# A change to a kernel

A Trainium2 kernel in Tile. Each change is traced through the code before it is run; then its result is given, and at the end why.

## The inputs

From the reference program:

~~~python
D_MODEL = 1024
BATCH = 1
SEQ = 256
DEPTH = 1
N_HEADS = 8
HEAD_DIM = 64
ATTN_WIDTH = N_HEADS * HEAD_DIM
MOBA_BLOCK = 256
MOBA_TOPK = 3
Q_CHUNK = 64
ROPE_THETA = 500000.0
ROT_DIM = HEAD_DIM // 4
CONV_GROUPS = 8
CONV_WIDTH = 512
CONV_K = 3
D_FF = 2816
FFN_CONV_K = 3
GATE_WIDTH = 2 * D_MODEL
IN_WIDTH = 3 * ATTN_WIDTH + 3 * CONV_WIDTH + GATE_WIDTH
DEEPNORM_ALPHA = (2.0 * DEPTH) ** 0.25
DEEPNORM_BETA = (8.0 * DEPTH) ** -0.25
LN_EPS = 1e-5
kernel_name = "hybrid_moba_shortconv_convffn_deepnorm"
_drawn_inputs = setup_inputs
def setup_inputs(seed: int = 0) -> dict:
    key = jax.random.key(seed)
    ks = jax.random.split(key, 16)
    f32 = jnp.float32
    nrm = lambda k, shape, s: jax.random.normal(k, shape, f32) * s
    return {
        "x": jax.random.normal(ks[0], (BATCH, SEQ, D_MODEL), f32),
        "positions": jnp.broadcast_to(jnp.arange(SEQ, dtype=jnp.int32), (BATCH, SEQ)),
        "w_in": nrm(ks[1], (DEPTH, D_MODEL, IN_WIDTH), D_MODEL ** -0.5),
        "b_gate": nrm(ks[2], (DEPTH, GATE_WIDTH), 0.1),
        "w_attn_out": nrm(ks[3], (DEPTH, ATTN_WIDTH, D_MODEL), ATTN_WIDTH ** -0.5),
        "conv_w_mix": nrm(ks[4], (DEPTH, CONV_K, CONV_WIDTH), CONV_K ** -0.5),
        "w_conv_out": nrm(ks[5], (DEPTH, CONV_WIDTH, D_MODEL), CONV_WIDTH ** -0.5),
        "w_o": nrm(ks[6], (DEPTH, D_MODEL, D_MODEL), DEEPNORM_BETA * D_MODEL ** -0.5),
        "ln1_g": 1.0 + nrm(ks[7], (DEPTH, D_MODEL), 0.02),
        "ln1_b": nrm(ks[8], (DEPTH, D_MODEL), 0.02),
        "w_up": nrm(ks[9], (DEPTH, D_MODEL, 2 * D_FF), D_MODEL ** -0.5),
        "conv_w_ffn": nrm(ks[10], (DEPTH, FFN_CONV_K, 2 * D_FF), FFN_CONV_K ** -0.5),
        "w_down": nrm(ks[11], (DEPTH, D_FF, D_MODEL), DEEPNORM_BETA * D_FF ** -0.5),
        "ln2_g": 1.0 + nrm(ks[12], (DEPTH, D_MODEL), 0.02),
        "ln2_b": nrm(ks[13], (DEPTH, D_MODEL), 0.02),
    }
def setup_inputs(seed=0):
    import zlib
    import numpy as np
    out = dict(_drawn_inputs(seed))
    spreads = {}
    factors = {'b_gate': 5.188, 'ln1_g': 2.749, 'ln1_b': 2.867, 'ln2_g': 2.891, 'ln2_b': 2.747}
    for name, (base, spread) in spreads.items():
        noise = np.random.default_rng([zlib.crc32(name.encode()), seed]).standard_normal(out[name].shape)
        drawn = base * np.exp(spread * noise) if base else spread * noise
        out[name] = __import__('jax').numpy.asarray(drawn.astype(out[name].dtype))
    for name, factor in factors.items():
        out[name] = (out[name] * factor).astype(out[name].dtype)
    return out
~~~

## The kernel

This version passes the check below. Parts that the changes do not touch are left out, as marked.

~~~python
import math
from contextlib import ExitStack
import concourse.bass as bass
import concourse.tile as tile
from concourse import mybir
from concourse._compat import with_exitstack
F32 = mybir.dt.float32
F32R = mybir.dt.float32r
BF16 = mybir.dt.bfloat16
I32 = mybir.dt.int32
AF = mybir.ActivationFunctionType
ALU = mybir.AluOpType
P = 128
S = 256
D = 1024
KT = D // P
H = 8
HD = 64
AW = 512
CW = 512
DFF = 2816
NP = DFF // P
ALPHA = 2.0 ** 0.25
EPS = 1e-5
SCALE = 1.0 / math.sqrt(HD)
NEG = -1e30
INV_FREQ = [1.0, 0.1939227432012558, 0.03760603070259094, 0.007292664609849453,
            0.0014142135623842478, 0.00027424818836152554, 5.318295734468848e-05,
            1.0313385246263351e-05]
TWO_PI = 6.283185307179586
PI_LO = 3.1415925
MAGIC = 12582912.0
def two_pi_parts(n, bits):
    parts, rest = [], TWO_PI
    for _ in range(n):
        e = math.floor(math.log2(rest))
        q = 2.0 ** (e - bits + 1)
        c = math.floor(rest / q) * q
        parts.append(c)
        rest -= c
    parts.append(rest)
    return parts
CHUNK = 1024
PIECES = {c: (0, 512, 1024) for c in (1, 3)}
ACT_ISSUES = ((1, 0), (1, 512))
OFF_V, OFF_B, OFF_C, OFF_H, OFF_G = 2 * AW, 3 * AW, 3 * AW + CW, 3 * AW + 2 * CW, 3 * AW + 3 * CW
TAIL = 8
GATES = ((0, 0), (1, 0), (0, 1), (1, 1))
GROUPS = NP // 2
def ffn_order():
    order = []
    for c in range(1, GROUPS):
        order.append(("u", c))
        if c in DOWN_AFTER:
            order.append(("d", DOWN_AFTER.index(c)))
    done = sum(kind == "d" for kind, _ in order)
    return order + [("d", d) for d in range(done, GROUPS)]
DOWN_AFTER = (3, 5, 7, 9)
FFN_ORDER = ffn_order()
def plan():
    chunks, units, first = [], [], {}
    def chunk(*us):
        for k, n, blocks in us:
            assert k * n in (S, CHUNK)
            chunks.append([len(units)])
            units.append((len(units), 0, k, n, blocks))
    def mark(name):
        first[name] = len(units)
    def cols(w, c0):
        chunk(*[(8, P, [(w, 0, 8, c0 + u * P, c0 + (u + 1) * P)]) for u in range(2)])
    def rows(w, k):
        chunk(*[(1, D, [(w, k + u, k + u + 1, 0, D)]) for u in range(2)])
    mark("qk")
    for k in range(KT):
        chunk((1, S, [("xT", k, k + 1, 0, S)]), (2, 512, [("w_in", k, k + 1, 0, 1024)]))
    def wide(w, c0):
        for half in range(2):
            chunk(*[(2, 512, [(w, k, k + 2, c0, c0 + 512)]) for k in (4 * half, 4 * half + 2)])
    for off in (OFF_B, OFF_H, OFF_C, OFF_V):
        mark(off)
        wide("w_in", off)
    for i, (branch, half) in enumerate(GATES):
        mark(("g", i))
        wide("w_in", OFF_G + branch * D + half * 512)
    for nm in ("co", "ao"):
        for half in range(2):
            mark((nm, half))
            chunk(*[(2, 512, [(nm, k, k + 2, half * 512, half * 512 + 512)]) for k in (0, 2)])
    mark("wo")
    for k in range(0, 8, 2):
        rows("w_o", k)
    for kind, c in [("u", 0)] + FFN_ORDER:
        mark((kind, c))
        if kind == "d":
            rows("w_dn", 2 * c)
            continue
        for half in range(2):
            chunk(*[(2, 512, [("w_up", k, k + 1, c0, c0 + 256)
                              for k in (4 * half + 2 * u, 4 * half + 2 * u + 1)
                              for c0 in (256 * c, DFF + 256 * c)]) for u in range(2)])
    return chunks, units, first
def transfers(chunks, units):
    out, at = [], 0
    for c, us in enumerate(chunks):
        end = units[us[-1]][1] + units[us[-1]][2] * units[us[-1]][3]
        cuts = PIECES.get(c, (0, end))
        assert cuts[-1] == end
        out.append([])
        for a, b in zip(cuts, cuts[1:]):
            out[c].append((a, b, at))
            at += P * (b - a)
    return out
@with_exitstack
def layer_kernel(ctx: ExitStack, tc: tile.TileContext, x, wpack, cpack, b_gate, ln1_g, ln1_b, ln2_g, ln2_b, out):
    nc = tc.nc
    cst = ctx.enter_context(tc.tile_pool(name="cst", bufs=1))
    big = ctx.enter_context(tc.tile_pool(name="big", bufs=1))
    wp = ctx.enter_context(tc.tile_pool(name="wp", bufs=1))
    tmp = ctx.enter_context(tc.tile_pool(name="tmp", bufs=1))
    psum = ctx.enter_context(tc.tile_pool(name="psum", bufs=4, space=bass.MemoryType.PSUM))
    single = ExitStack()
    ps_pool = single.enter_context(tc.tile_pool(name="ps", bufs=4, space=bass.MemoryType.PSUM))
    ctx.enter_context(tc.manual_schedule())
    def acc_bank(name):
        return psum.tile([P, 512], F32, tag="acc", name=name)
    def ps_bank(name):
        return ps_pool.tile([P, 512], F32, tag="ps", name=name)
    def scratch(shape, name, bufs=None, tag="scr"):
        return tmp.tile(shape, F32, tag=tag, name=name, bufs=bufs or 5)
    RAW_BUFS, HL_BUFS, PR_BUFS = 6, 9, 4
    TURN = nc.sync
    chunks, plan_units, U = plan()
    blocks = transfers(chunks, plan_units)
    units = [dict(chunk=c, off=off, shape=(k, n), h=None, l=None) for c, off, k, n, _ in plan_units]
    raws = []
    TN = {}
    HOMES = {U["wo"]: ("xT", 0, 2), U["wo"] + 1: ("xT", 1, 2), U["u", 0] + 3: ("e8", 0, 1)}
    def issue_dma(c):
        while len(raws) <= c and len(raws) < len(chunks):
            i = len(raws)
            if i < U[OFF_B] and i % 2 == 0:
                t = scratch([P, S], f"x{i // 2}")
            else:
                t = wp.tile([P, CHUNK], F32, tag="raw", name=f"raw{i}", bufs=RAW_BUFS)
            raws.append(t)
            for a, b, off in blocks[i]:
                queue = nc.scalar if (i, a) in ACT_ISSUES else nc.sync
                queue.dma_start(t[:, a:b], wpack[off:off + P * (b - a)].rearrange("(p n) -> p n", p=P))
    def order_for(u):
        c = u + RAW_BUFS - 1
        issue_dma(max(c, min(2 * c - u, U[OFF_B] - 1)) if u < U[OFF_B] else c)
    def alloc(u, part, tag):
        k, n = units[u]["shape"]
        home = HOMES.get(u)
        if home:
            tag, i, count = home
            if (tag, "w") not in TN:
                TN[tag, "w"] = big.tile([P, 2 * count, CHUNK], F32R, tag=tag, name=f"w_{tag}")
            units[u][part] = TN[tag, "w"][:, 2 * i + (part == "l")].rearrange("p (k n) -> p k n", k=k)
            return
        units[u][part] = wp.tile([P, k, n], F32R, tag=tag, name=f"{tag}{u}", bufs=HL_BUFS)
        if u in SUMS:
            units[u]["+" + part] = ends_home(SUMS[u], part)
    SUMS = {U["d", GROUPS - TAIL // 2] + j: j for j in range(TAIL)}
    def ends_home(j, part):
        if j == 0:
            return tmp.tile([P, 512], F32R, tag="gb", name=f"end{part}", bufs=2)[:, 0:258]
        if "ends" not in TN:
            TN["ends"] = big.tile([P, TAIL - 1, 2, 272], F32R, tag="xT", name="ends")
        return TN["ends"][:, j - 1, int(part == "l"), 0:258]
    def split_start(u):
        order_for(u)
        alloc(u, "h", "wh")
        alloc(u, "l", "wl")
    def split_h(u):
        order_for(u)
        alloc(u, "h", "wh")
        nc.scalar.activation(units[u]["h"], raw_of(u), AF.Copy)
        if u in SUMS:
            j, end = SUMS[u], units[u]["+h"]
            nc.scalar.activation(scratch([P, 512], f"sum{j}"), raw_of(u)[:, 0, 512:1024], AF.Copy, accum_out=sums[:, j:j + 1])
            nc.scalar.activation(end[:, 0:256], raw_of(u)[:, 0, 768:1024], AF.Copy)
    def split_l(u):
        alloc(u, "l", "wl")
        nc.vector.tensor_tensor(units[u]["l"], raw_of(u), units[u]["h"].bitcast(F32), op=ALU.subtract)
        if u in SUMS:
            h, l, both = units[u]["+h"], units[u]["+l"], sums[:, SUMS[u]:SUMS[u] + 1].to_broadcast([P, 2])
            nc.vector.tensor_tensor(l[:, 0:256], raw_of(u)[:, 0, 768:1024], h[:, 0:256].bitcast(F32), op=ALU.subtract)
            nc.gpsimd.tensor_copy(h[:, 256:258], both)
            nc.gpsimd.tensor_tensor(l[:, 256:258], both, h[:, 256:258].bitcast(F32), op=ALU.subtract)
    def raw_of(u):
        un = units[u]
        k, n = un["shape"]
        return raws[un["chunk"]][:, un["off"]:un["off"] + k * n].rearrange("p (k n) -> p k n", k=k)
    def split_part(u, k0, k1, eng=None):
        un = units[u]
        hl_split(un["h"][:, k0:k1], un["l"][:, k0:k1], raw_of(u)[:, k0:k1], eng)
    def split(u, eng=None):
        if u < len(units) and units[u]["h"] is None:
            split_start(u)
            split_part(u, 0, units[u]["shape"][0], eng)
    def hl_split(h, l, src, eng=None):
        nc.scalar.activation(h, src, AF.Copy)
        (eng or nc.vector).tensor_tensor(l, src, h.bitcast(F32), op=ALU.subtract)
    ones = nc.const_aps.tensor(1.0, [P, P], BF16)
    sums = cst.tile([P, 64], F32, name="sums")
    mean = sums[:, TAIL + 2:TAIL + 6]
    ident = cst.tile([P, P], F32, name="ident")
    nc.gpsimd.memset(ident, 0.0)
    nc.gpsimd.affine_select(out=ident, in_=ident, compare_op=ALU.not_equal, fill=1.0, base=0,
                            pattern=[[-1, P]], channel_multiplier=1)
    issue_dma(3)
    warm = ps_bank("warm")
    def warm_up(n):
        for i in range(n):
            nc.tensor.matmul(warm[:, 0:P], ones, ones, start=True, stop=True)
    warm_up(32)
    mask = tmp.tile([P, 512], F32, tag="gb", name="mask", bufs=2)
    nc.gpsimd.memset(mask[:, 0:384], 0.0)
    nc.gpsimd.affine_select(out=mask[:, 256:384], in_=mask[:, 256:384], compare_op=ALU.is_ge, fill=NEG, base=0,
                            pattern=[[-1, P]], channel_multiplier=1)
    MASK = mask[:, 128:384]
    PCOL = [slice(0, 128), slice(128, 384)]
    neghalf = cst.tile([P, 1], F32, name="neghalf")
    nc.gpsimd.memset(neghalf, -0.5)
    neghalf2 = cst.tile([P, 1], F32, name="neghalf2")
    invf = cst.tile([P, 8], F32, name="invf")
    for i, f in enumerate(INV_FREQ):
        nc.gpsimd.memset(invf[:, i:i + 1], f)
    consts = cst.tile([P, 146], F32, name="consts")
    posi = consts[:, 144:146].bitcast(I32)
    xT = big.tile([P, KT, 2, S], F32R, tag="xT", name="xT")
    xh, xl = xT[:, :, 0], xT[:, :, 1]
    def w_ffn(tap, j):
        return consts[:, tap * 44 + j:tap * 44 + j + 1]
    def w_mix(tap, j):
        return consts[:, 132 + tap * 4 + j:133 + tap * 4 + j]
    cs = cst.tile([P, 2, 2, 8], F32, name="cs")
    RT = {}
    def rope_tables(step):
        if step == 0:
            posf = cst.tile([P, 2], F32, name="posf")
            nc.vector.tensor_copy(posf, posi)
            RT["a"] = cst.tile([P, 2, 8], F32, name="ang")
            nc.vector.tensor_tensor(RT["a"], posf[:, :, None].to_broadcast([P, 2, 8]),
                                    invf[:, None, :].to_broadcast([P, 2, 8]), op=ALU.mult)
            RT["n"] = cst.tile([P, 2, 2, 8], F32, name="nrev")
            RT["r"] = cst.tile([P, 2, 2, 8], F32, name="rrem")
# ... lines 249 to 254 left out
        elif step == 1:
            for f in range(2):
                nc.vector.scalar_tensor_tensor(r[:, f], n[:, f], -parts[0], ang, op0=ALU.mult, op1=ALU.add)
            for c in parts[1:3]:
                nc.vector.scalar_tensor_tensor(r, n, -c, r, op0=ALU.mult, op1=ALU.add)
        else:
            for c in parts[3:]:
                nc.vector.scalar_tensor_tensor(r, n, -c, r, op0=ALU.mult, op1=ALU.add)
# ... lines 263 to 265 left out
    def mm3(o, ah, al, bh, bl, start, stop):
        nc.tensor.matmul(o, ah, bh, start=start, stop=False)
        nc.tensor.matmul(o, ah, bl, start=False, stop=False)
        nc.tensor.matmul(o, al, bh, start=False, stop=stop)
    def unit_rows(u, k0, banks, ah, al, first, last, ts=(0, 1)):
        un = units[u]
        nk = un["shape"][0]
        for t in ts:
            for k in range(nk):
                mm3(banks[t], ah[:, k0 + k, t * P:(t + 1) * P], al[:, k0 + k, t * P:(t + 1) * P],
                    un["h"][:, k, :], un["l"][:, k, :], first and k == 0, last and k == nk - 1)
    def unit_cols(u, o, bh, bl, n0=0):
        un = units[u]
        nk = un["shape"][0]
        for k in range(nk):
            wh, wl = un["h"][:, k, n0:n0 + P], un["l"][:, k, n0:n0 + P]
            nc.tensor.matmul(o, wh, bh[:, k, :], start=k == 0, stop=False)
            nc.tensor.matmul(o, wh, bl[:, k, :], start=False, stop=False)
            nc.tensor.matmul(o, wl, bh[:, k, :], start=False, stop=k == nk - 1)
    def unit_cols_wide(u, bank, b):
        un = units[u]
        nk = un["h"].shape[1]
        for k in range(nk):
            nc.tensor.matmul(bank, un["h"][:, k, :], b[:, k].rearrange("p a s -> p (a s)"), start=k == 0, stop=False)
        for k in range(nk):
            nc.tensor.matmul(bank[:, 0:S], un["l"][:, k, :], b[:, k, 0], start=False, stop=k == nk - 1)
    LA = 4
    cur = {"u": 0}
    def ahead(u):
        for v in range(cur["u"], u + LA + 1):
            split(v)
        cur["u"] = max(cur["u"], u + LA + 1)
    QUADS = P // 32
    turned = ctx.enter_context(tc.tile_pool(name="turned", bufs=2, space=bass.MemoryType.DRAM))
    taps = [cst.tile([P, 2, S + 1], F32, name=f"tap{r}") for r in range(2)]
    second = tmp.tile([P, S + 1], F32, tag="z", name="second", bufs=1)
# ... lines 302 to 304 left out
    def rows_of(x):
        return x.rearrange("p (b i) -> p b i", i=32)
    def turn512(out, rows):
        nc.vector.transpose(out.rearrange("p q g i -> p g q i"), rows.rearrange("p (g q j) -> p g q j", g=4, j=32))
    qk = big.tile([P, 2, 2, AW], F32, tag="rows", name="qk")
    qks = big.tile([P, 2, QUADS, 2, 4, 32], F32, tag="x", name="qks")
    qkT = big.tile([P, 2, KT, S], F32R, tag="b16", name="qkT")
    vpt = big.tile([P, 3584], F32R, tag="c16", name="vpt")
    vp = vpt[:, 0:2048].rearrange("p (t g e d) -> p t g e d", t=2, g=4, e=4)
    PT = [vpt[:, 2048:3584].rearrange("p (a j n) -> p a j n", a=2, j=2)]
    aT = big.tile([P, 2, 4, S], F32R, tag="d8", name="aT")
    yT = big.tile([P, 2, 4, S], F32R, tag="e8", name="yT")
    def rope(t):
        xv = qk[:, t].rearrange("p a (h d) -> p (a h) d", d=HD)[:, :, 0:16].rearrange("p h (i f) -> p h i f", i=2)
        a = scratch([P, 16, 2, 8], f"ra{t}")
        b = scratch([P, 16, 2, 8], f"rb{t}")
        co = cs[:, 0, t][:, None, None, :].to_broadcast([P, 16, 2, 8])
        si = cs[:, 1, t][:, None, None, :].to_broadcast([P, 16, 2, 8])
        nc.vector.tensor_tensor(a, xv, co, op=ALU.mult)
        nc.vector.tensor_tensor(b, xv, si, op=ALU.mult)
        nc.vector.tensor_tensor(xv[:, :, 0, :], a[:, :, 0, :], b[:, :, 1, :], op=ALU.subtract)
        nc.vector.tensor_tensor(xv[:, :, 1, :], a[:, :, 1, :], b[:, :, 0, :], op=ALU.add)
    def qk_turn(t):
        for a in range(2):
            turn512(qks[:, t, :, a], qk[:, t, a])
    def qk_write(t):
        if t == 0:
            TN["qkd"] = turned.tile([P, 2, QUADS, 256], F32, tag="qk", name="qkd", bufs=1)
        for b in range(QUADS):
            nc.sync.dma_start(TN["qkd"].rearrange("(q j) t b r -> j t b q r", q=QUADS)[:, t, b],
                              qks[32 * b:32 * b + 32, t].rearrange("j q a g i -> j q (a g i)"))
    def qk_read():
        land = TN["qkl"] = big.tile([P, 2, QUADS, KT, 32], F32, tag="rows", name="qkl")
        nc.sync.dma_start(land.rearrange("p t b f i -> p (t b f i)"), TN["qkd"].rearrange("p t b r -> p (t b r)"))
    def qkl(n):
        return TN["qkl"].rearrange("p t b f i -> p f (t b) i")[:, 2 * n:2 * n + 2]
    def qk_part(a, n):
        return qkT[:, a, 2 * n:2 * n + 2, :].rearrange("p f (b i) -> p f b i", i=32)
    def qk_high(n):
        nc.scalar.activation(qk_part(0, n), qkl(n), AF.Copy)
    def qk_low(n):
        nc.vector.tensor_tensor(qk_part(1, n), qkl(n), qk_part(0, n).bitcast(F32), op=ALU.subtract)
    SB, SM, PR = {}, {}, {}
    def scores(ps):
        for p in ps:
            SB[p] = [ps_bank(f"s{p}_{j}") for j in range(2)]
        for p in ps:
            for t in range(2):
                n = (t + 1) * P
                if t == 0:
                    for a in range(2):
                        for j in range(2):
                            hs = slice(j * HD, (j + 1) * HD)
                            nc.tensor.matmul(SB[p][j][:, 0:256].rearrange("p (b n) -> p b n", b=2)[:, 0:2 - a],
                                             qkT[hs, a, p, 0:P], qkT[hs, 0:2 - a, 4 + p, 0:P], start=a == 0, stop=a == 1)
                    continue
                for a, b in ((0, 0), (0, 1), (1, 0)):
                    for j in range(2):
                        hs = slice(j * HD, (j + 1) * HD)
                        nc.tensor.matmul(SB[p][j][:, t * 256:t * 256 + n], qkT[hs, a, p, t * P:(t + 1) * P],
                                         qkT[hs, b, 4 + p, 0:n], start=a + b == 0, stop=a == 1)
    def low_scores(p):
        low = TN["sl", p] = scratch([P, 2, P], f"sl{p}")
        for j in range(2):
            nc.scalar.activation(low[:, j], SB[p][j][:, P:2 * P], AF.Copy)
        nc.gpsimd.affine_select(out=low, in_=low, compare_op=ALU.is_ge, fill=NEG, base=0, pattern=[[0, 2], [-1, P]],
                                channel_multiplier=1)
    def masked(p, t):
        if t == 0:
            SM[p] = (scratch([P, 2, 384], f"sm{p}", tag="pr", bufs=PR_BUFS),
                     tmp.tile([P, 16], F32, tag="st", name=f"st{p}", bufs=4))
        sm, st = SM[p]
        for j in range(2):
            nc.vector.tensor_tensor_reduce(
                out=sm[:, j, PCOL[t]], in0=SB[p][j][:, t * 256:t * 256 + P * (t + 1)], in1=MASK if t else TN["sl", p][:, j], scale=SCALE,
                scalar=-3.0e38, op0=ALU.add, op1=ALU.max, accum_out=st[:, 2 * t + j:2 * t + j + 1])
        if t == 1:
            nc.vector.tensor_scalar(st[:, 4:8], st[:, 0:4], -1.0, None, op0=ALU.mult)
    def exps(p):
        sm, st = SM[p]
        for t in range(2):
            for j in range(2):
                i = 2 * t + j
                nc.scalar.activation(sm[:, j, PCOL[t]], sm[:, j, PCOL[t]], AF.Exp, bias=st[:, 4 + i:5 + i],
                                     accum_out=st[:, 8 + i:9 + i])
        PR[p] = (sm, st)
    def normalize(p):
        pr, st = PR[p]
        for t in range(2):
            for j in range(2):
                i = 2 * t + j
                nc.scalar.activation(pr[:, j, PCOL[t]], pr[:, j, PCOL[t]], AF.Copy, scale=st[:, 12 + i:13 + i])
    def inverse(p):
        st = PR[p][1]
        nc.vector.reciprocal(st[:, 12:16], st[:, 8:12])
    def probs_turn(p):
        pr = PR[p][0]
        stg = scratch([P, QUADS, 6, 32], f"ps{p}", tag="ps", bufs=2)
        nc.vector.transpose(stg.rearrange("p q m i -> p m q i"),
                            pr.rearrange("p j n -> p (j n)").rearrange("p (m q i) -> p m q i", q=QUADS, i=32))
        TN["ps", p] = stg
    def probs_write(p):
        d = turned.tile([P, QUADS, 192], F32, tag="pt", name=f"pd{p}")
        TN["pd", p] = d
        nc.sync.dma_start(d, TN.pop(("ps", p)).rearrange("p q m i -> p q (m i)"))
    def probs_read(p):
        land = PR.pop(p)[0].rearrange("p j n -> p (j n)").rearrange("p (b m i) -> p b m i", b=QUADS, i=32)
        d = TN.pop(("pd", p))
        for q in range(QUADS):
            nc.sync.dma_start(land[32 * q:32 * q + 32].rearrange("j b m i -> j b (m i)"),
                              d.rearrange("(b j) q r -> j b q r", b=QUADS)[:, :, q])
        TN["pl", p] = land.rearrange("p b m i -> p m b i")
    def probs_part(p, a):
        return PT[p % 3][:, a].rearrange("p j (m b i) -> p (j m) b i", m=3, i=32)
    def probs_high(p):
        if 0 < p < 3:
            PT.append(big.tile([P, 2, 2, 384], F32R, tag=("x", "rows")[p - 1], name=f"PT{p}"))
        nc.scalar.activation(probs_part(p, 0), TN["pl", p], AF.Copy)
    def probs_low(p):
        nc.vector.tensor_tensor(probs_part(p, 1), TN.pop(("pl", p)), probs_part(p, 0).bitcast(F32), op=ALU.subtract)
    def attend(p):
        PR[p, "o"] = [ps_bank(f"av{p}_{j}") for j in range(2)]
        for j in range(2):
            b = PR[p, "o"][j]
            v = [vp[:, t, p, 2 * j:2 * j + 2].rearrange("p e d -> p (e d)") for t in range(2)]
            nc.tensor.matmul(b.rearrange("p (a q) -> p a q", a=2), v[0], PT[p % 3][:, :, j, 0:256], start=True, stop=False)
            nc.tensor.matmul(b.rearrange("p (a q) -> p a q", a=2)[:, :, 128:256], v[1], PT[p % 3][:, :, j, 256:384],
                             start=False, stop=True)
    def attend_act(p):
        PR[p, "c"] = scratch([P, 2, S], f"ac{p}")
        for j in range(2):
            hs, ls = slice(j * HD, (j + 1) * HD), slice((1 - j) * HD, (2 - j) * HD)
            nc.scalar.activation(PR[p, "c"][hs, 0], PR[p, "o"][j][hs, S:2 * S], AF.Copy)
            nc.scalar.activation(PR[p, "c"][hs, 1], PR[p, "o"][j][ls, 0:S], AF.Copy)
    def attend_dve(p):
        c = PR[p, "c"]
        for j in range(2):
            hs = slice(j * HD, (j + 1) * HD)
            nc.vector.tensor_tensor(c[hs, 0], PR[p, "o"][j][hs, 0:S], c[hs, 0], op=ALU.add)
        nc.gpsimd.tensor_tensor(c[:, 0], c[:, 0], c[:, 1], op=ALU.add)
    def attend_high(p):
        nc.scalar.activation(aT[:, 0, p, :], PR[p, "c"][:, 0], AF.Copy)
    def attend_low(p):
        nc.vector.tensor_tensor(aT[:, 1, p, :], PR.pop((p, "c"))[:, 0], aT[:, 0, p, :].bitcast(F32), op=ALU.subtract)
    tasks, ended, pending = [], {}, []
    QK_LATE = 3
    def task(name, needs, act=None, dve=None, cost=0.0, pe=None):
        tasks.append((name, needs, act, dve, cost, pe))
    def step(k, budget, ahead):
        now, more = [], True
        while more:
            more = False
            for t in list(tasks):
                name, needs, act, dve, cost, pe = t
                if any(n not in ended or ended[n] + lag > k for n, lag in needs):
                    continue
                if not pe and cost and (budget <= 0 or cost > budget + 0.3):
# ... lines 462 to 466 left out
                if pe:
                    pe()
                else:
                    now.append(t)
                break
# ... lines 472 to 478 left out
    def evac_rows(i, banks):
        for t in range(2):
            nc.scalar.activation(qk[:, t, i, :], banks[t], AF.Copy)
    def v_high(t):
        nc.scalar.activation(vp[:, t, :, 0:4:3], GB["v"][t].rearrange("p (g e d) -> p g e d", g=4, e=2), AF.Copy)
    def v_low(t):
        nc.vector.tensor_tensor(vp[:, t, :, 1:3], GB["v"][t].rearrange("p (g e d) -> p g e d", g=4, e=2),
                                vp[:, t, :, 0:4:3].bitcast(F32), op=ALU.subtract)
    C0 = U[OFF_B]
    def x_split(k):
        hl_split(xh[:, k, :], xl[:, k, :], raws[2 * k])
    def qk_split(k):
        if k < KT:
            x_split(k)
            u = U["qk"] + 2 * k + 1
            if k < 3:
                split_start(u)
                split_part(u, 0, 1)
                split_part(u, 1, 2)
            split(u)
    banks = [[acc_bank(f"{m}{t}") for t in range(2)] for m in "qk"]
    def qk_passes(k, m, ts, ps):
        un = units[U["qk"] + 2 * k + 1]
        wh, wl = un["h"][:, m, :], un["l"][:, m, :]
        for t in ts:
            for p in ps:
                nc.tensor.matmul(banks[m][t], (xl if p == 2 else xh)[:, k, t * P:(t + 1) * P], wl if p == 1 else wh,
                                 start=k == 0 and p == 0, stop=k == KT - 1 and p == 2)
    split_start(1)
    nc.sync.dma_start(consts, cpack)
# ... lines 509 to 518 left out
    qk_split(2)
    for k in range(1, KT):
        for m in range(2):
            if k >= KT - 2:
                split(C0 + 2 * (k - KT + 2) + m)
            qk_passes(k, m, (0, 1), (0, 1, 2))
            if k == KT - 1:
                evac_rows(m, banks[m])
        qk_split(k + 2)
# ... lines 528 to 530 left out
    CB = {}
    def conv_h_act():
        CB["h"] = [scratch([P, CW], f"ch{t}") for t in range(2)]
        for t in range(2):
            nc.scalar.activation(CB["h"][t], GB["h"][t], AF.Copy)
    def conv_z(t):
        z = CB["h"][t]
        nc.vector.tensor_tensor(z, GB["c"][t], z, op=ALU.mult)
        turn512(CB["s"][:, 0, t], z)
    def conv_b(t):
        if t == 0:
            CB["s"] = big.tile([P, 2, 2, QUADS, 4, 32], F32, tag="x", name="convs")
        turn512(CB["s"][:, 1, t], GB["b"][t])
    def conv_write(n):
        d = turned.tile([2, P, 512], F32, tag="cv", name=f"cvd{n}")
        CB["d", n] = d
        nc.sync.dma_start(d.rearrange("t p n -> p t n"), CB["s"][:, n].rearrange("p t q g i -> p t (q g i)"))
    def conv_read(n):
        if n == 1:
            CB["l"] = big.tile([P, 2, 2 * QUADS, 4, 32], F32, tag="rows", name="convl")
        dv = CB.pop(("d", n)).rearrange("t (b j) (q r) -> j (t b) q r", b=QUADS, q=QUADS)
        for q in range(QUADS):
            nc.sync.dma_start(CB["l"][32 * q:32 * q + 32, n].rearrange("j b g i -> j b (g i)"), dv[:, :, q])
    def mix_act(g):
        nc.scalar.activation(rows_of(taps[g % 2][:, 0, 1:S + 1]), CB["l"][:, 0, :, g], AF.Copy, scale=w_mix(0, g))
    def mix_dve(g):
        z, sec = CB["l"][:, 0, :, g], second
        nc.vector.scalar_tensor_tensor(rows_of(sec[:, 1:S + 1]), z, w_mix(1, g), rows_of(taps[g % 2][:, 0, 0:S]),
                                       op0=ALU.mult, op1=ALU.add)
        nc.vector.scalar_tensor_tensor(z, z, w_mix(2, g), rows_of(sec[:, 0:S]), op0=ALU.mult, op1=ALU.add)
    def mix_pool(g):
        z = CB["l"][:, 0, :, g]
        nc.gpsimd.tensor_tensor(z, z, CB["l"][:, 1, :, g], op=ALU.mult)
    def mix_high(h):
        nc.scalar.activation(yT[:, 0, 2 * h:2 * h + 2].rearrange("p g (b i) -> p g b i", i=32),
                             CB["l"][:, 0].rearrange("p b g i -> p g b i")[:, 2 * h:2 * h + 2], AF.Copy)
    def mix_low(h):
        part = [yT[:, a, 2 * h:2 * h + 2].rearrange("p g (b i) -> p g b i", i=32) for a in range(2)]
        nc.vector.tensor_tensor(part[1], CB["l"][:, 0].rearrange("p b g i -> p g b i")[:, 2 * h:2 * h + 2],
                                part[0].bitcast(F32), op=ALU.subtract)
    GB = {}
    gates = None
    def gate_bias(i):
        branch, half = GATES[i]
        GB["b", i] = tmp.tile([P, 512], F32, tag="gb", name=f"gb{i}", bufs=2)
        nc.sync.dma_start(GB["b", i], bass.AP(tensor=b_gate.tensor, offset=b_gate.offset + branch * D + half * 512,
                                              ap=[[0, P], [1, 512]]))
    def gate_dve(i, t):
        nc.vector.tensor_tensor(gates[:, i, t], GB["g", i][t], GB["b", i], op=ALU.add)
    def gate_act(i, t):
        nc.scalar.activation(gates[:, i, t], gates[:, i, t], AF.Sigmoid)
    def rope_turn(t):
        rope(t)
        qk_turn(t)
        qk_write(t)
    MX = {}
    def mix_conv(t, n):
        g = gates[:, 2 * n + 1, t]
        nc.vector.tensor_tensor(g, g, GB["co", t, n], op=ALU.mult)
    def mix_attn(t, n):
        g, c = gates[:, 2 * n, t], gates[:, 2 * n + 1, t]
        nc.vector.tensor_tensor(g, g, GB["ao", t, n], op=ALU.mult)
    def mix_add(t, n):
        g, c = gates[:, 2 * n, t], gates[:, 2 * n + 1, t]
        (nc.vector if t and n else nc.gpsimd).tensor_tensor(g, g, c, op=ALU.add)
    def mix_turn(t, n):
        g = gates[:, 2 * n, t]
        MX["s", t, n] = scratch([P, QUADS, 4, 32], f"ms{t}{n}")
        turn512(MX["s", t, n], g)
    def mix_write(t, n):
        MX["d", t, n] = turned.tile([P, 512], F32, tag="mx", name=f"md{t}{n}")
        nc.sync.dma_start(MX["d", t, n], MX.pop(("s", t, n)).rearrange("p q g i -> p (q g i)"))
    def mix_read(t, n):
        land = MX["l", t, n] = scratch([P, QUADS, 4, 32], f"ml{t}{n}")
        d = MX.pop(("d", t, n)).rearrange("(b j) (q r) -> j b q r", b=QUADS, q=QUADS)
        for q in range(QUADS):
            nc.sync.dma_start(land[32 * q:32 * q + 32].rearrange("j b g i -> j b (g i)"), d[:, :, q])
    def mT_part(a, t, n):
        return mT[:, a, 4 * n:4 * n + 4, t * P:(t + 1) * P].rearrange("p g (b i) -> p g b i", i=32)
    def mixed(t, n):
        nc.scalar.activation(mT_part(0, t, n), MX["l", t, n].rearrange("p b g i -> p g b i"), AF.Copy)
        nc.vector.tensor_tensor(mT_part(1, t, n), MX.pop(("l", t, n)).rearrange("p b g i -> p g b i"),
                                mT_part(0, t, n).bitcast(F32), op=ALU.subtract)
    def load_ln1(c, i):
        TN["ln1", c, i] = scratch([P, 512], f"ln1{c}{i}", tag="pr", bufs=PR_BUFS)
        g = (ln1_g, ln1_b)[i]
        nc.gpsimd.dma_start(TN["ln1", c, i], bass.AP(tensor=g.tensor, offset=g.offset + 512 * c, ap=[[0, P], [1, 512]]))
    def load_x(t):
        if t == 0:
            TN["x"] = big.tile([P, 2, D], F32, tag="x", name="xr")
        nc.sync.dma_start(TN["x"][:, t], x[0, t * P:(t + 1) * P])
    LATE = dict(cy=((0, 1), (4, 6)), ay=((2, 3), (5, 7)), ma=((2, 3), (5, 7)), mt=((3, 4), (6, 7)), mw=((4, 5), (7, 8)),
                mr=((5, 6), (8, 8)))
    def late_task(name, early, late=None):
        for t in range(2):
            for n in range(2):
                gate = [(("gg", 2 * n + (name == "cy"), t), 0)] if name in ("cy", "ay") else []
                task((name, t, n), [(("late", LATE[name][t][n]), 0)] + gate, early and (lambda t=t, n=n: early(t, n)),
                     late and (lambda t=t, n=n: late(t, n)))
# ... lines 630 to 653 left out
    task("br", [("bw", 2), (("qk", 0), 0), (("qk", 1), 0), (("qk", 2), 0), (("qk", 3), 0)], pe=lambda: conv_read(1))
    task(("x", 0), [(("at", 3), 1)], pe=lambda: load_x(0))
    task(("x", 1), [(("late", 10), 0)], pe=lambda: load_x(1))
    for c in range(2):
# ... lines 658 to 670 left out
    for p in range(4):
        task(("ph", p), [(("pr", p), 2)] + ([], [("zr", 1)], [(("yh", 0), 1), (("yh", 1), 1)], [(("at", 0), 1)])[p], None, lambda p=p: probs_high(p))
        task(("pl", p), [(("ph", p), 1)], None, lambda p=p: probs_low(p), 0.8)
        task(("at", p), [(("pl", p), 3), (("m", p % 2 + 2), 1)] + ([(("ad", p - 2), 1)] if p > 1 else []), pe=lambda p=p: attend(p))
        task(("ad", p), [(("at", p), 1)], lambda p=p: attend_act(p), lambda p=p: attend_dve(p), 0.7)
        task(("ah", p), [(("ad", p), 1)], lambda p=p: attend_high(p), lambda p=p: attend_low(p), 0.33)
    for i in range(4):
        task(("gb", i), [(("m", 3), 2)] if i == 1 else [(("gs", i - 2, 1), 2)] if i else [("gb", 1)], pe=lambda i=i: gate_bias(i))
        for t in range(2):
            task(("gs", i, t), [(("g", i), 1), (("gb", i), 1), ("s1", 0)], None, lambda i=i, t=t: gate_dve(i, t), 0.6)
# ... lines 681 to 689 left out
    def mid_ahead(k):
        la = LA + max(0, min(2, (k - 8) // 4))
        while done["h"] < min(k + la + 2, MID):
            split_h(C0 + done["h"])
            done["h"] += 1
        while done["l"] < min(k + la + 1, MID):
            split_l(C0 + done["l"])
            done["l"] += 1
    def mid_slot(k, budget=1.6):
        step(k, budget, mid_ahead)
    ended["start"] = 0
    MID = U["co", 0] + 8 - C0
    for nm, off in (("b", OFF_B), ("h", OFF_H), ("c", OFF_C), ("v", OFF_V)):
        GB[nm] = [acc_bank(f"{nm}{t}") for t in range(2)]
        for c in range(4):
            u = U[off] + c
            unit_rows(u, 2 * c, GB[nm], xh, xl, c == 0, c == 3)
            if c == 3:
                ended["g" + nm] = u - C0
            mid_slot(u - C0)
    gates = big.tile([P, 4, 2, 512], F32, tag="b16", name="gates")
    for i in range(4):
        GB["g", i] = [acc_bank(f"g{i}{t}") for t in range(2)]
        ended["g0", i] = U["g", i] - C0
        for c in range(4):
            u = U["g", i] + c
            unit_rows(u, 2 * c, GB["g", i], xh, xl, c == 0, c == 3)
            if c == 3:
                ended["g", i] = u - C0
            mid_slot(u - C0)
    mT = big.tile([P, 2, KT, S], F32R, tag="c16", name="mT")
    Y0 = U["co", 0] - C0
    SPLITS = {2: (9,), 3: (10,), 4: (11,), 5: (12, 13), 6: (14,), 7: (15,), 8: (16, 17), 9: (18, 19), 10: (20,)}
    def late_ahead(k):
        mid_ahead(k)
        for j in SPLITS.get(k - Y0, ()):
            split_h(U["co", 0] - 1 + j)
        for j in SPLITS.get(k - Y0, ()):
            split_l(U["co", 0] - 1 + j)
    def late_slot(k):
        ended["late", k - Y0] = k
        step(k, 9, late_ahead)
    k = Y0
    while done["l"] < done["h"]:
        split_l(C0 + done["l"])
        done["l"] += 1
    OUTPUTS = [(nm, 0, n) for nm in ("co", "ao") for n in range(2)] + [(nm, 1, n) for n in range(2) for nm in ("co", "ao")]
    for nm, t, n in OUTPUTS:
        src = yT if nm == "co" else aT
        bank = GB[nm, t, n] = (acc_bank if nm == "co" else ps_bank)(f"{nm}{t}{n}")
        for c in range(2):
            unit_rows(U[nm, n] + c, 2 * c, {t: bank}, src[:, 0], src[:, 1], c == 0, c == 1, ts=(t,))
        ended[nm, t, n] = k
        late_slot(k)
        k += 1
    def norm_stats(r, stats, pieces):
        mv = tmp.tile([P, 4], F32, tag="mv", name="mv", bufs=4)
        nc.vector.bn_aggr(mv[:, 0:2], stats[:, 0:pieces, :])
        nc.gpsimd.tensor_tensor(mv[:, 3:4], mv[:, 1:2], neghalf, op=ALU.pow)
        return mv
    def norm_apply(o, r, mv, g, b):
        nc.vector.scalar_tensor_tensor(o, r, mv[:, 0:1], g, op0=ALU.subtract, op1=ALU.mult)
        nc.vector.scalar_tensor_tensor(o, o, mv[:, 3:4], b, op0=ALU.mult, op1=ALU.add)
    def norm_second(r, mv, ln, cs):
        nc.vector.scalar_tensor_tensor(r[:, cs], r[:, cs], mv[:, 3:4], ln[:, 1, cs], op0=ALU.mult, op1=ALU.add)
    def norm_first(r, mv, ln, cs):
        nc.vector.scalar_tensor_tensor(r[:, cs], r[:, cs], mv[:, 0:1], ln[:, 0, cs], op0=ALU.subtract, op1=ALU.mult)
    x1 = big.tile([P, 2, D], F32, tag="d8", name="x1")
    x1T = big.tile([P, KT, 2, S], F32R, tag="xT", name="x1T")
    def residual(t, nh, bank, res, r, stats, piece, c0, c1):
        nc.vector.scalar_tensor_tensor(r[:, c0:c1], res[:, t, c0:c1], ALPHA, bank[:, c0 - nh * 512:c1 - nh * 512],
                                       op0=ALU.mult, op1=ALU.add)
        nc.vector.bn_stats(stats[:, piece, :], r[:, c0:c1])
        if piece == 0:
            nc.vector.tensor_scalar(stats[:, 0, 2:3], stats[:, 0, 2:3], EPS * D, None, op0=ALU.add)
    def norm1(t, r, stats):
        mv = norm_stats(r, stats, 2)
        for c in range(2):
            cc = slice(c * 512, (c + 1) * 512)
            norm_apply(x1[:, t, cc], r[:, cc], mv, TN["ln1", c, 0], TN["ln1", c, 1])
    def wo_rows(ks, t, banks, nhs=(0, 1)):
        for ps in ((0, 1), (2,)):
            for k in ks:
                un = units[U["wo"] + k]
                for nh in nhs:
                    for p in ps:
                        nc.tensor.matmul(banks[nh], mT[:, p // 2, k, t * P:(t + 1) * P],
                                         un["hl"[p % 2]][:, 0, nh * 512:(nh + 1) * 512],
                                         start=k == 0 and p == 0, stop=k == 7 and p == 2)
    xr = TN["x"]
    r1 = [xr[:, t] for t in range(2)]
    st1 = [tmp.tile([P, 4, 6], F32, tag="stats", name=f"stats{t}", bufs=2) for t in range(2)]
    banks = [acc_bank(f"o0{nh}") for nh in range(2)]
    for c in range(4):
        wo_rows((2 * c, 2 * c + 1), 0, banks)
        late_slot(k)
        k += 1
    for nh in range(2):
        residual(0, nh, banks[nh], xr, r1[0], st1[0], nh, nh * 512, nh * 512 + 512)
    mv = norm_stats(r1[0], st1[0], 2)
    halves = [slice(0, 512), slice(512, D)]
    for c, cc in enumerate(halves):
        nc.vector.scalar_tensor_tensor(x1[:, 0, cc], r1[0][:, cc], mv[:, 0:1], TN["ln1", c, 0], op0=ALU.subtract, op1=ALU.mult)
    mixed(1, 1)
    for c, cc in enumerate(halves):
        nc.vector.scalar_tensor_tensor(x1[:, 0, cc], x1[:, 0, cc], mv[:, 3:4], TN["ln1", c, 1], op0=ALU.mult, op1=ALU.add)
    nc.scalar.activation(neghalf2, neghalf, AF.Silu)
    banks = [acc_bank(f"o1{nh}") for nh in range(2)]
    for c in range(2):
        wo_rows((2 * c, 2 * c + 1), 1, banks)
        if c == 0:
            split(U["u", 0] + 1)
            split(U["u", 0] + 2)
        else:
            split(U["u", 0] + 3)
        step(k, 9, lambda k: None)
        k += 1
    step(k, 9, lambda k: None)
    assert not tasks, [t[0] for t in tasks]
    wo_rows(range(4, 8), 1, banks, (0,))
    def x1_transpose(t, cs=(0, 1)):
        for c in cs:
            b = ps_bank(f"x1t{t}{c}")
            for j in range(4):
                nc.tensor.transpose(b[:, j * P:(j + 1) * P], x1[:, t, (4 * c + j) * P:(4 * c + j + 1) * P], ident)
            hl_split(x1T[:, 4 * c:4 * c + 4, 0, t * P:(t + 1) * P], x1T[:, 4 * c:4 * c + 4, 1, t * P:(t + 1) * P],
                     b.rearrange("p (j t) -> p j t", j=4))
    def load_ln2():
        TN["ln2"] = big.tile([P, 2, D], F32, tag="e8", name="ln2")
        for i, g in enumerate((ln2_g, ln2_b)):
            nc.gpsimd.dma_start(TN["ln2"][:, i, :], bass.AP(tensor=g.tensor, offset=g.offset, ap=[[0, P], [1, D]]))
    FT = {}
    def f_tile(i):
        g = i // 8
        if g not in FT:
            FT[g] = big.tile([P, 8, 2, S], F32R, tag=("b16", "c16", "b16")[g], name=f"f{g}")
        return FT[g][:, i % 8]
    stg = big.tile([P, 2, 2, QUADS, 4, 32], F32, tag="rows", name="stg")
    uts = big.tile([P, 2, 2 * QUADS, 4, 32], F32, tag="x", name="uts")
    UT, FF, DR, reads = {}, {}, {}, {}
    def exchange(c):
        d = turned.tile([2, P, 512], F32, tag="u", name=f"ud{c}")
        UT[c] = uts[:, c % 2]
        DR[c] = d
        TURN.dma_start(d.rearrange("t p n -> p t n"), stg[:, c % 2].rearrange("p t q g i -> p t (q g i)"))
    def collect(c):
        dv = DR.pop(c).rearrange("t (b j) (q r) -> j (t b) q r", b=QUADS, q=QUADS)
        for q in range(QUADS):
            TURN.dma_start(UT[c][32 * q:32 * q + 32].rearrange("j b g i -> j b (g i)"), dv[:, :, q])
    def unit_of(i, a):
        return UT[i // 2][:, :, 2 * a + i % 2, :]
    def conv_act(i, a):
        j = a * NP + i
        nc.scalar.activation(rows_of(taps[i % 2][:, a, 1:S + 1]), unit_of(i, a), AF.Copy, scale=w_ffn(0, j))
    def conv_dve(i, a):
        j = a * NP + i
        first, sec = taps[i % 2][:, a], second
        if a == 0:
            FF["c", i] = scratch([P, 2, S], f"fc{i}", tag="pr", bufs=PR_BUFS)
        nc.vector.scalar_tensor_tensor(rows_of(sec[:, 1:S + 1]), unit_of(i, a), w_ffn(1, j), rows_of(first[:, 0:S]),
                                       op0=ALU.mult, op1=ALU.add)
        nc.vector.scalar_tensor_tensor(rows_of(FF["c", i][:, a]), unit_of(i, a), w_ffn(2, j), rows_of(sec[:, 0:S]),
                                       op0=ALU.mult, op1=ALU.add)
    def glu_act(i):
        FF["s", i] = scratch([P, S], f"fs{i}")
        nc.scalar.activation(FF["s", i], FF["c", i][:, 0], AF.Silu)
    def glu_dve(i):
        FF["f", i] = scratch([P, S], f"ff{i}")
        nc.gpsimd.tensor_tensor(FF["f", i], FF.pop(("s", i)), FF.pop(("c", i))[:, 1], op=ALU.mult)
    def high_act(i):
        nc.scalar.activation(f_tile(i)[:, 0, :], FF["f", i], AF.Copy)
    def low_dve(i):
        ft = f_tile(i)
        nc.vector.tensor_tensor(ft[:, 1, :], FF.pop(("f", i)), ft[:, 0, :].bitcast(F32), op=ALU.subtract)
    def take(k, budget):
        out, used = [], set()
        for item in list(pending):
            if budget > 0 and item[0] <= k and item[1] not in used:
                used.add(item[1])
                out.append(item)
                pending.remove(item)
                budget -= item[2]
        return out
    def release(c, at):
        for e in range(2):
            i = 2 * c + e
            for a in range(2):
                pending.append((at, i, 1.0, lambda i=i, a=a: conv_act(i, a), lambda i=i, a=a: conv_dve(i, a)))
            pending.append((at, i, 0.45, lambda i=i: glu_act(i), lambda i=i: glu_dve(i)))
            pending.append((at, i, 0.45, lambda i=i: high_act(i), lambda i=i: low_dve(i)))
    residual(1, 0, banks[0], xr, r1[1], st1[1], 0, 0, 512)
    x1_transpose(0)
# ... lines 882 to 886 left out
    def up0_rows(t):
        bank = acc_bank("up0_1") if t else ps_bank("up0_0")
        for c in range(4):
            if t == 0 and c == 3:
                x1_transpose(1, (0,))
            unit_rows(u0 + c, 2 * c, {t: bank}, x1T[:, :, 0], x1T[:, :, 1], c == 0, c == 3, ts=(t,))
        return bank
    b0 = up0_rows(0)
    x1_transpose(1, (1,))
    turn512(stg[:, 0, 0], b0)
    for v in range(4, 8):
        split(u0 + v)
    cur["u"] = u0 + 8
    b1 = up0_rows(1)
    turn512(stg[:, 0, 1], b1)
    exchange(0)
    reads[0] = 0
    release(0, 4)
    single.close()
    pairs = ctx.enter_context(tc.tile_pool(name="pairs", bufs=2, space=bass.MemoryType.PSUM))
    def ps_pair(name):
        return pairs.tile([P, 2, 512], F32, tag="pair", name=name)
    dacc = [[acc_bank(f"d{t}{nh}") for nh in range(2)] for t in range(2)]
    def down(i, ts=(0, 1), nhs=(0, 1)):
        un = units[U["d", i // 2] + i % 2]
        ft = f_tile(i)
        for t in ts:
            for nh in nhs:
                mm3(dacc[t][nh], ft[:, 0, t * P:(t + 1) * P], ft[:, 1, t * P:(t + 1) * P],
                    un["h"][:, 0, nh * 512:(nh + 1) * 512], un["l"][:, 0, nh * 512:(nh + 1) * 512],
                    i == 0, i == NP - 1 or (t == 1 and nh == 1 and i == NP - TAIL - 1))
    def down_part(i, bank, c):
        un = units[U["d", i // 2] + i % 2]
        fh, fl = (f_tile(i)[:, a, P:2 * P] for a in range(2))
        n = 258 if c == 3 else 256
        wh, wl = (un["+" + part] if c == 3 else un[part][:, 0, c * 256:(c + 1) * 256] for part in "hl")
        for a, b in ((fh, wh), (fh, wl), (fl, wh)):
            nc.tensor.matmul(bank[:, 0:n], a, b, start=False, stop=i == NP - 1 and a is fl, skip_group_check=True)
    seq = []
    for kind, c in FFN_ORDER:
        if kind == "u":
            seq += [("u", (c, h), U["u", c] + h) for h in range(4)]
        else:
            seq += [("d" if 2 * c < NP - TAIL else "t", 2 * c + e, U["d", c] + e) for e in range(2)]
    done = {"h": cur["u"] - seq[0][2], "l": cur["u"] - seq[0][2]}
    def slot(k, budget=1.5):
# ... lines 933 to 935 left out
        for item in items:
            item[3]()
        la = LA if k < 20 else LA + 1
        while done["h"] < min(len(seq), k + la + 2):
            split_h(seq[done["h"]][2])
# ... lines 941 to 948 left out
    for k, (kind, i, u) in enumerate(seq[:tail_from]):
        if k == LN2_AT:
            load_ln2()
        if kind == "u":
            c, h = i
            if h == 0:
                pair = ps_pair(f"up{c}")
            unit_rows(u, 2 * h, [pair[:, 0], pair[:, 1]], x1T[:, :, 0], x1T[:, :, 1], h == 0, h == 3)
            if h == 3:
                turn512(stg[:, c % 2, 0], pair[:, 0])
                turn512(stg[:, c % 2, 1], pair[:, 1])
                exchange(c)
                reads[k + 2] = c
                release(c, k + 5)
        else:
            down(i)
        slot(k, 0.5 if kind == "u" and i[1] == 3 else 1.5)
    ln2 = TN["ln2"]
    last = {}
    def finish(t):
        r = x1[:, t]
        stats = tmp.tile([P, 4, 6], F32, tag="stats", name=f"rstats{t}", bufs=2)
        if t == 0:
# ... lines 972 to 975 left out
            for c in range(2, 4):
                last[c] = ps_pair(f"e{c}")[:, 0]
                nc.vector.scalar_tensor_tensor(last[c][:, 0:256], x1[:, 1, c * 256:c * 256 + 256], ALPHA,
                                               dacc[1][1][:, c * 256 - 512:c * 256 - 256], op0=ALU.mult, op1=ALU.add)
                nc.scalar.activation(scratch([P, 256], f"half{c}"), last[c][:, 0:256], AF.Copy,
                                     accum_out=sums[:, TAIL + c - 2:TAIL + c - 1])
            nc.vector.tensor_tensor(last[3][:, 256:258], sums[:, TAIL:TAIL + 1].to_broadcast([P, 2]),
                                    sums[:, TAIL + 1:TAIL + 2].to_broadcast([P, 2]), op=ALU.add)
            for nh in range(2):
                residual(t, nh, dacc[t][nh], x1, r, stats, nh, nh * 512, nh * 512 + 512)
        else:
            for i in range(NP - TAIL, NP):
                down(i, (t,), (0,))
# ... lines 989 to 992 left out
            for c in (3, 2):
# ... lines 994 to 997 left out
                if c == 3:
                    nc.vector.scalar_tensor_tensor(mean[:, 3:4], last[3][:, 256:257], 1.0 / D, mean[:, 2:3], op0=ALU.mult, op1=ALU.add)
                    norm_first(r, mean[:, 3:4], ln2, slice(0, 512))
                    nc.vector.scalar_tensor_tensor(r[:, cc], last[c][:, 0:256], mean[:, 3:4], ln2[:, 0, cc], op0=ALU.subtract, op1=ALU.mult)
        mv = norm_stats(r, stats, 2 if t == 0 else 4)
        if t == 0:
            for c in range(2):
# ... lines 1005 to 1015 left out
_INS = ['x', 'b_gate', 'ln1_g', 'ln1_b', 'ln2_g', 'ln2_b']
def packed(inputs):
    import numpy as np
    f = {k: np.asarray(v) for k, v in inputs.items()}
    mats = dict(xT=f["x"][0].T, w_in=f["w_in"][0], ao=f["w_attn_out"][0], co=f["w_conv_out"][0], w_o=f["w_o"][0],
                w_up=f["w_up"][0], w_dn=f["w_down"][0])
    chunks, units, _ = plan()
    rows = np.zeros((len(chunks), P, CHUNK), np.float32)
    for c, off, k, n, blocks in units:
        for w, k0, k1, c0, c1 in blocks:
# ... lines 1026 to 1033 left out
def kernel(**inputs):
# ... lines 1035 to 1039 left out
    for name, a in {**{n: np.ascontiguousarray(inputs[n]) for n in _INS}, **packed(inputs)}.items():
        arrays[f"in_{name}"] = a
        aps[name] = nc.dram_tensor(f"in_{name}", a.shape, mybir.dt.from_np(a.dtype), kind="ExternalInput").ap()
    o = nc.dram_tensor("out_0", (1, S, D), F32, kind="ExternalOutput").ap()
# ... lines 1044 to 1048 left out
~~~

## The check

Each version is built for the chip and then run in the instruction-level simulator with its race detector on. The run must end, and the outputs must be finite and agree with the reference within bounds. A version can fail by a data race, a semaphore race, a deadlock, NaN or inf, wrong values, a read of memory that it has not written, or a refusal by the build. The simulator fills memory that was never written with NaN and refuses most reads of bytes that still belong to an earlier tile. Tile gives a tile its slot at its first write; tiles of one tag take their slots in the order in which the code first writes them, while other ready work may be reordered; a deadlock over slots is found when the kernel is built.

## Change 1, to the kernel above

~~~diff
--- before.py
+++ after.py
@@ -47,6 +47,7 @@
 TAIL = 8
 GATES = ((0, 0), (1, 0), (0, 1), (1, 1))
 GROUPS = NP // 2
+STEP = 4
 def ffn_order():
     order = []
     for c in range(1, GROUPS):
@@ -158,7 +159,9 @@
                 TN[tag, "w"] = big.tile([P, 2 * count, CHUNK], F32R, tag=tag, name=f"w_{tag}")
             units[u][part] = TN[tag, "w"][:, 2 * i + (part == "l")].rearrange("p (k n) -> p k n", k=k)
             return
-        units[u][part] = wp.tile([P, k, n], F32R, tag=tag, name=f"{tag}{u}", bufs=HL_BUFS)
+        home = wp.tile([P, CHUNK + 32], F32R, tag=tag, name=f"{tag}{u}", bufs=HL_BUFS - (part == "l"))
+        at = STEP * ((u if part == "h" else 5 * u + 3) % 8) if u >= U["u", 1] else 0
+        units[u][part] = home[:, at:at + k * n].rearrange("p (k n) -> p k n", k=k)
         if u in SUMS:
             units[u]["+" + part] = ends_home(SUMS[u], part)
     SUMS = {U["d", GROUPS - TAIL // 2] + j: j for j in range(TAIL)}
@@ -755,7 +758,7 @@
     def norm_first(r, mv, ln, cs):
         nc.vector.scalar_tensor_tensor(r[:, cs], r[:, cs], mv[:, 0:1], ln[:, 0, cs], op0=ALU.subtract, op1=ALU.mult)
     x1 = big.tile([P, 2, D], F32, tag="d8", name="x1")
-    x1T = big.tile([P, KT, 2, S], F32R, tag="xT", name="x1T")
+    x1T = big.tile([P, KT, 2, S + STEP], F32R, tag="xT", name="x1T")[:, :, :, 0:S]
     def residual(t, nh, bank, res, r, stats, piece, c0, c1):
         nc.vector.scalar_tensor_tensor(r[:, c0:c1], res[:, t, c0:c1], ALPHA, bank[:, c0 - nh * 512:c1 - nh * 512],
                                        op0=ALU.mult, op1=ALU.add)
~~~

### Trace

1. The hunks in order.
   - Hunk 1 adds `STEP = 4`.
   - Hunk 2, in `alloc`: tags `wh` and `wl` now take `[P, CHUNK + 32]` tiles. `wh` keeps 9 slots and `wl` gets `HL_BUFS - 1` = 8. From `U["u", 1]` on, the view starts 0 to 28 elements in.
   - Hunk 3: `x1T` (tag `xT`) gets rows of S + 4 = 260 elements, cut back to 256.

2. Space.
   - The old `wh`/`wl` total is 18 x 4096 = 73728 bytes; the new one is 17 x 4224 = 71808.
   - Tag `xT` grows from 16384 to 8 x 2 x 260 x 4 = 16640.
   - Net change is -1664 bytes, so there is no space fault.

3. Could the shifted view leave its tile?
   - The largest `at` is 4 x 7 = 28, and 28 + 1024 = 1052 is below 1056.
   - Both (2, 512) and (1, 1024) hold 1024 elements of a contiguous run, so the rearrange is legal.
   - Starts are multiples of 16 bytes, so fp32 alignment holds. Writer and readers all go through `units[u][part]`; in bounds.

4. Does the padded `x1T` break a reader?
   - `hl_split` writes `x1T[:, 4c:4c+4, a, t*P:(t+1)*P]`.
   - `unit_rows` reads `ah[:, k0+k, t*P:(t+1)*P]`, within 0..255, so pad columns are never read.
   - `unit_cols_wide` merges `a s`, which padding would forbid, but no printed call passes `x1T`.

5. Does `wl` with 8 slots hold in the middle phase?
   - `mid_ahead(k)` runs `split_l` up to index k + la with la at most 6. The slot wanted belonged to k - 2, whose matmuls are already issued. Closed by `while done["l"] < min(k + la + 1, MID)`.

6. Late phase. Number units from `U["co", 0]` = 0: co/ao are 0..7, wo is 8..15, and ("u", 0) is 16..19.
   - `HOMES` moves 8, 9 and 19 out of `wl`. `SPLITS` entry j means unit j - 1.
   - Slots 0 to 3: units 0..7 fill all eight places, while 8 and 9 go home.
   - Slot 4 comes after (co,1,0), so 0 and 1 are free; unit 10 enters.
   - Slot 5 comes after (ao,1,0), so 4 and 5 are free; 11 and 12 enter. Live: 2,3,6,7,10,11,12 = 7. A free pool serves this.
   - Slot 6: 2 and 3 leave, 13 enters, 6 live.
   - Slot 7: 6 and 7 leave, 14 enters, 5 live.
   - Slot 8: 15 and 16 enter, 7 live.

7. Slot 9, `SPLITS[9] = (18, 19)`: units 17 and 18 enter.
   - Have any of 10..15 been released? `wo_rows` for t = 0 reads them, but `wo_rows(..., 1, banks)` reads them again, and that is written after slot 11.
   - Units 16..18 wait for `up0_rows`, later still. The live set is 10..18, nine tiles. The old 9 slots held exactly that; the new `wl` has 8.

8. Is the ninth only delayed?
   - Unit 18's low half is written by `nc.vector.tensor_tensor` in `split_l`. It needs unit 10's release, which is the p = 1 matmul of k = 2 in the t = 1 pass with c = 1. Nothing earlier frees a place, since all of 10..17 have later reads.
   - Under `manual_schedule` the vector work written afterwards stays behind this subtract. The Trainium skill's PSUM page makes the VectorE queue strict FIFO.
   - The t = 1, k = 2 matmul is written after the t = 1 matmuls of k = 0 and 1, whose p = 2 pass needs the low half of `mT` from `mixed(1, 0)`, a vector subtract fed by `mix_read(1, 0)`, whose late index is `mr=(..., (8, 8))`. The task placing `mixed(1, 0)` and the order inside `step` are left out. If it follows slot 9's split, the cycle is complete: subtract waits for matmul, matmul for `mixed`, `mixed` for subtract.
   - Even if it came first, a release that only later-written matmuls give must be found while slots are handed out. Only a builder that runs PE ahead of the blocked vector queue would get through.

9. `wh` in the same place: 9 live against 9 slots, fits. The shortage is in `wl` alone.

10. FFN and tail, briefly.
   - Look-ahead is at most 5, so the wanted slot is already read.
   - The tail keeps `TAIL` = 8 low halves, which equals 8 slots once earlier down units have ended. The loop after `tail_from` is partly left out.

11. Weighing.
   - Shapes, offsets and space close.
   - The removed `wl` slot leaves nine live low halves for eight places at late slot 9, before any later phase. The forecast is a slot deadlock found at the build. The remaining doubt is the unseen place of `mixed(1, 0)` and how far PE may run ahead.

Verdict before the run: it deadlocks (chance of passing: 20 in 100).

### Result

The version deadlocked.

~~~text
DeadlockException: Deadlock detected!
Tile wl66_1619 (needed by I-1620, InstTensorTensor from kernel.py::188) is waiting for a slot of tag 'wl' of pool 'wp' (bufs=8); all of that tag's slots are held by wl58_1463, wl59_1495, wl60_1497, wl61_1524, wl62_1551, wl63_1593, wl64_1595, wl65_1617.
Tile raw72_1634 (needed by I-1635, InstDMACopy from kernel.py::149) is waiting for a slot of tag 'raw' of pool 'wp' (bufs=6); all of that tag's slots are held by raw66_1520, raw67_1547, raw68_1585, raw69_1589, raw70_1609, raw71_1613.
If the tiles on a line above must be live at the same time, raise bufs= for their tag or give some of them another tag.
  line 1047, in kernel: with tile.TileContext(nc) as tc:
~~~

## Trying a fix

Steps 7 and 8 found it: with `U["co", 0]` = 48, `wl66` is unit 18 and the holders `wl58` to `wl65` are units 10 to 17, all with later reads. The `raw` line follows: `raw66` awaits the blocked subtract. One low half needs another home; `rows` is idle after `attend(2)` until `stg`.

~~~diff
--- before.py
+++ after.py
@@ -136,5 +136,5 @@
     raws = []
     TN = {}
-    HOMES = {U["wo"]: ("xT", 0, 2), U["wo"] + 1: ("xT", 1, 2), U["u", 0] + 3: ("e8", 0, 1)}
+    HOMES = {U["wo"]: ("xT", 0, 2), U["wo"] + 1: ("xT", 1, 2), U["wo"] + 2: ("rows", 0, 1), U["u", 0] + 3: ("e8", 0, 1)}
     def issue_dma(c):
         while len(raws) <= c and len(raws) < len(chunks):
~~~

Unit 10 now lives in `rows`, so late slot 9 leaves units 11 to 18, eight low halves for eight slots. Its pair takes 2 x 1024 x 4 = 8192 bytes, exactly the size of `rows`, so space does not grow. Its last reads are written before `stg`, and `PT2` ends before slot 4. The 20 to 23 group makes seven live. What remains is a left-out user of `rows` or a fault in the partly unseen tail. Chance of passing: 87 in 100.

The patched version passed the check.

The run confirms that `wl` can keep the change's eight slots once `rows` holds unit 10; it was not run on a chip. The patch cures the fault and keeps all three hunks, though no run tested one alone. It ties unit 10's split to the release of `PT2`. That no left-out line uses `rows` in between was likely only, as the forecast allows. No other place needs mending in the printed lines.

## Why change 1 failed

The message reports a tile that waits while all slots of its tag are held. A slot is freed only after the last use of its tile. Before the change, `bufs=HL_BUFS` gave `wl` nine slots, exactly enough for late slot 9. The wo halves cannot leave earlier, because `wo_rows` reads them again for `t` = 1 after that slot.

On a chip no hazard arises, since the build yields no program.

On a chip. The build stops while the instructions are being ordered, so no program exists and nothing reaches a chip.

The trace in hindsight. The forecast was right, by the true cause. Step 7 decided it, and the message prints the set that it counts. Steps 2, 3, 5 and 6 hold as well.

Step 8's cycle through `mixed(1, 0)` rests on left-out lines and is still likely only; the result settles just that the tensor queue does not escape. Step 10's tail count also rested on left-out lines. The patched version ran the tail with eight `wl` slots and passed, so that count is borne out. The shifted views and the padded `x1T` remain in the patched version, so those closures hold for the check.

To carry over. When a change takes a slot from a tag, count the live tiles at every phase, each from its first write to its last use, including the prefetched tiles of the next phase. Here the last use is the second reading, in `wo_rows` for `t` = 1. A lookahead bound that holds in the regular loop does not cover a hand-written schedule such as `SPLITS`.
